# A change to a kernel

A Trainium2 kernel in raw Bass. Each change is traced through the code before it is run; then its result is given, and at the end why.

## The inputs

From the reference program:

~~~python
D_MODEL = 1024
BATCH = 1
SEQ = 512
DEPTH = 1
CHUNK = 64
LEFT_CHUNKS = 8
BAND = LEFT_CHUNKS + 1
EPS = 1e-5
D_FF = 2816
SSD_HEADS = 16
SSD_HEAD_DIM = 64
SSD_INNER = SSD_HEADS * SSD_HEAD_DIM
SSD_GROUPS = 2
SSD_STATE = 128
CONV_WIDTH = 4
CONV_DIM = SSD_INNER + 2 * SSD_GROUPS * SSD_STATE
ATT_HEADS = 8
ATT_HEAD_DIM = 64
ATT_INNER = ATT_HEADS * ATT_HEAD_DIM
MAX_REL = 256
MIX_WIDTH = SSD_INNER + ATT_INNER
PROJ_DIM = SSD_INNER + CONV_DIM + SSD_HEADS + 3 * ATT_INNER
DEPTH_2 = 2
PLE_DIM = 256
N_A_LAYERS = DEPTH_2 // 2
N_B_LAYERS = DEPTH_2 - N_A_LAYERS
GDN_HEADS = 8
GDN_HEAD_DIM = 128
GDN_WIDTH = GDN_HEADS * GDN_HEAD_DIM
GDN_CHUNK = 64
SB_HEADS = 8
SB_HEAD_DIM = 128
SB_WIDTH = SB_HEADS * SB_HEAD_DIM
SB_BLOCK = 128
FFN_HIDDEN = -(-8 * D_MODEL // (3 * 256)) * 256
EPS_2 = 1e-6
_drawn_inputs = setup_inputs
def setup_inputs(seed=0):
    out = dict(first_inputs(seed))
    for name, value in second_inputs(seed + 1).items():
        if name != "x":
            out[name + "_2"] = value
    return out
def setup_inputs(seed=0):
    import zlib
    import numpy as np
    out = dict(_drawn_inputs(seed))
    spreads = {}
    factors = {'ffn1_norm': 3.893,
     'ssd_norm': 3.308,
     'rel_bias': 8.0,
     'ffn2_norm': 6.852,
     'ln_mix_2': 3.123,
     'ln_ffn_2': 3.433,
     'ln_ple_2': 8.0,
     'gdn_norm_2': 5.903,
     'kv_norm_2': 5.655,
     'k_norm_2': 8.0,
     'sb_q_norm_2': 8.0}
    for name, (base, spread) in spreads.items():
        noise = np.random.default_rng([zlib.crc32(name.encode()), seed]).standard_normal(out[name].shape)
        drawn = base * np.exp(spread * noise) if base else spread * noise
        out[name] = __import__('jax').numpy.asarray(drawn.astype(out[name].dtype))
    for name, factor in factors.items():
        out[name] = (out[name] * factor).astype(out[name].dtype)
    return out
~~~

## The kernel

This version passes the check below. Parts that the changes do not touch are left out, as marked.

~~~python
from contextlib import ExitStack, contextmanager
import numpy as np
import concourse.bass as bass
from concourse import mybir
F32, F32R = mybir.dt.float32, mybir.dt.float32r
ALU, ACT, AX = mybir.AluOpType, mybir.ActivationFunctionType, mybir.AxisListType
P = 128
T = 512
NB = T // P
# ... lines 10 to 16 stand in the diff
REL = 256
GDN_HEADS = 8
EPS_1, EPS_2 = 1e-5, 1e-6
UNIT = 8 * P
W_SLOTS, RAW_SLOTS = 4, 2
# ... lines 22 to 25 left out
    plan, at = {}, 0
# ... lines 27 to 34 left out
COL, N_COL = column_plan()
LEVELS = (1, 2, 4, 8, 16, 32, 64)
MASKS = ["ident", "ones", "upper", "strict", "neg_tri", "neg_ones"] + [f"merge{b}" for b in LEVELS]
def constant_tiles():
    s, r = np.meshgrid(np.arange(P), np.arange(P), indexing="ij")
    tiles = [s == r, s >= 0, r >= s, r > s, -(s >= r).astype(np.float32), -np.ones((P, P))]
# ... lines 41 to 43 left out
class Walk:
    def __init__(self):
        self.unit = 0
        self.bank = 0
# ... lines 48 to 50 left out
        self.tiles = 0
        self.sums = 0
        self.norms = 0
        self.mids = 0
        self.gated = 0
        self.hups = 0
# ... lines 57 to 62 stand in the diff
        self.unit += count
        self.bank += count
        self.group ^= 1
        return at
    def square_layer(self, units):
        at = (self.unit, self.bank, self.group, self.prev_bank, self.squares)
# ... lines 69 to 74 left out
def each(eng, count, body, first=0, begin=0):
    at, end = begin + first, begin + count
    for u in range(begin, at):
        body(0, u)
    laps = (end - at) // 4
    if laps >= 2:
        with eng.Fori(0, laps) as i:
            for j in range(at, at + 4):
                body(i, j)
        at += laps * 4
    for u in range(at, end):
        body(0, u)
def tile_at(t, u):
    if isinstance(u, int):
        return t[:, u, :]
    return t[:, bass.ds(u, 1), :].rearrange("p a t -> p (a t)")
def col_at(t, u, n=1):
    return t[:, u:u + n] if isinstance(u, int) else t[:, bass.ds(u, n)]
FFN_UNITS = sum(2 * n + 2 * (n // 2) for n in HALVES)
AT_MIXER1 = FFN_UNITS
AT_MIXER2 = 2 * FFN_UNITS + 33 + 12
GATE_UNIT, OUT_UNIT = 25, 33
# ... lines 97 to 102 stand in the diff
    def place_of(item):
        return GATE_UNIT + item[1] if item[0] == "gate" else OUT_UNIT + 4 * item[1] + item[2]
    mixer2 = [24] + list(range(24)) + [place_of(item) for pair in FILLS + (TAIL2,) for item in pair]
# ... lines 106 to 112 left out
    order = list(range(count))
# ... lines 114 to 119 left out
        self.eng, self.sem, self.n, self.turn = eng, sem, 0, 0
# ... lines 121 to 136 left out
def build(nc, units, x_t, p_t, vectors, constants, rel_table, out_t):
    base = (nc.sbuf_base + 31) // 32 * 32
    limit = nc.sbuf_usable_end
    KB = 1024
    def place(name, at, shape, dtype=F32):
        size = int(np.prod(shape[1:])) * 4
        assert base + at + size <= limit, (name, base + at + size, limit)
        return nc.alloc_sbuf_tensor_at(name, shape, dtype, offset=base + at)
    with ExitStack() as ctx:
        def sem(name):
            return ctx.enter_context(nc.semaphore(name))
        raw = place("raw", 0, [P, RAW_SLOTS, UNIT])
        w_hi = place("w_hi", 8 * KB, [P, W_SLOTS, UNIT], F32R)
        w_lo = place("w_lo", 24 * KB, [P, W_SLOTS, UNIT], F32R)
        h = place("h", 40 * KB, [P, DK, T])
        x_hi = place("x_hi", 56 * KB, [P, DK, T], F32R)
        x_lo = place("x_lo", 72 * KB, [P, DK, T], F32R)
        mid_hi = place("mid_hi", 88 * KB, [P, 12, T], F32R)
        mid_lo = place("mid_lo", 112 * KB, [P, 12, T], F32R)
        rstd = place("rstd", 136 * KB, [P, T])
        sum_sq = place("sum_sq", 138 * KB, [P, T])
        sq = place("sq", 140 * KB, [P, 2, T])
        vec = place("vec", 144 * KB, [P, N_COL])
        assert N_COL <= 320
        const = place("const", 144 * KB + 1280, [P, len(MASKS), P])
        sel = place("sel", 144 * KB + 1280 + len(MASKS) * P * 4, [P, 40], F32R)
        XG, MID_HI, MID_LO = 56 * KB, 88 * KB, 112 * KB
        M = 152 * KB
        mask = {name: const[:, i, :] for i, name in enumerate(MASKS)}
# ... lines 166 to 172 stand in the diff
        r_fin = place("r_fin", MID_HI + 46 * KB, [P, T])
        qk = place("qk", M, [P, 8, T])
        v_tok = place("v_tok", M + 16 * KB, [P, NB, T])
        toep = place("toep", M + 24 * KB, [P, ATT_HEADS, T])
        bc = place("bc", M + 40 * KB, [P, 4, T])
        cs_row = place("cs_row", M + 48 * KB, [SSD_HEADS, T])
# ... lines 179 to 233 left out
        ps = ctx.enter_context(nc.psum_tensor("ps", [P, 8, T], F32))
# ... lines 235 to 237 left out
        s_w = [sem(f"unit_loaded_{i}") for i in range(RAW_SLOTS)]
        s_whi = sem("w_hi_ready")
        s_wlo = sem("w_lo_ready")
        s_used = sem("units_used")
        s_bank = sem("square_result_ready")
        s_free = sem("banks_free")
# ... lines 244 to 246 left out
        s_xlo = sem("x_lo_ready")
# ... lines 248 to 250 left out
        s_act1 = sem("gate_activated")
        s_prod = sem("gated_ready")
        s_mhi = sem("mid_hi_ready")
        s_mlo = sem("mid_lo_ready")
        s_dve = sem("vector_steps")
        s_act = sem("scalar_steps")
        s_hup = sem("h_updated")
        s_p = sem("p_loaded")
# ... lines 259 to 273 stand in the diff
            if w.norms == 0:
                pe.wait_ge(s_const2, 16)
            pe.wait_ge(s_sum, 8 * (w.norms + 1))
            nc.tensor.matmul(ps[:, bank, :], ones, sum_sq[:, :], start=True, stop=True).then_inc(s_msum, 1)
        def pe_column_layer(pe, w, count, after_first=None, x_hi=x_hi, x_lo=x_lo, sum_after=0):
            n0, b0, g = w.column_layer(count)
            def body(i, j):
                u, slot = i * 4 + j, (n0 + j) % W_SLOTS
                pe.wait_ge(s_wlo, n0 + u + 1)
                pe.wait_ge(s_free, b0 + u + 1)
                for k in range(DK):
                    if j == 0:
                        pe.wait_ge(s_xlo, w.tiles - DK + k + 1)
                    hi, lo = w_hi[:, slot, k * P:(k + 1) * P], w_lo[:, slot, k * P:(k + 1) * P]
                    out = ps[:, 4 * g + j % 4, :]
                    nc.tensor.matmul(out, hi, x_hi[:, k, :], start=(k == 0), stop=False)
                    nc.tensor.matmul(out, hi, x_lo[:, k, :], start=False, stop=False)
                    last = nc.tensor.matmul(out, lo, x_hi[:, k, :], start=False, stop=(k == DK - 1))
                last.then_inc(s_used, 1)
                if j == sum_after and after_first is not None:
                    after_first(4 * (g ^ 1))
            each(pe, count, body, first=sum_after + 1)
        def pe_square_half(pe, w, tiles, rhs, ready):
            n0, b0, g, prev, _ = w.square_layer(tiles // 2)
            for kp in range(tiles // 2):
                slot = (n0 + kp) % W_SLOTS
                pe.wait_ge(s_wlo, n0 + kp + 1)
                if kp == 0:
                    pe.wait_ge(s_free, prev + 4)
                for k2 in range(2):
                    k = 2 * kp + k2
                    ready(k)
                    r_hi, r_lo = rhs(k)
                    for m in range(4):
                        at = k2 * T + m * P
                        hi, lo = w_hi[:, slot, at:at + P], w_lo[:, slot, at:at + P]
                        out = ps[:, 4 * g + m, :]
                        nc.tensor.matmul(out, hi, r_hi, start=(k == 0), stop=False)
                        nc.tensor.matmul(out, hi, r_lo, start=False, stop=False)
                        last = nc.tensor.matmul(out, lo, r_hi, start=False, stop=(k == tiles - 1))
                        if k == tiles - 1 and m < 3:
                            last.then_inc(s_bank, 1)
                last.then_inc(s_used, 1)
        def wait_square(eng, layer, units_, m):
# ... lines 318 to 320 left out
            else:
                eng.wait_ge(s_used, n0 + units_)
        def act_round(act, i, n):
# ... lines 324 to 330 stand in the diff
            c = COL[gain][0] if gain else None
# ... lines 332 to 338 stand in the diff
                if squares:
                    if w.sums >= 2:
# ... lines 341 to 343 left out
                if gain == "final_mix":
# ... lines 345 to 347 left out
                    nc.scalar.activation(sq2[:, m % 2, :], h[:, m, :], ACT.Square, scale=vec[:, f:f + 1]).then_inc(s_sq2, 1)
        def dve_prep(dve, w, tiles, gain, squares=True, x_hi=x_hi, x_lo=x_lo):
            for m in tiles:
                if gain:
                    c = COL[gain][0] + m
                    dve.wait_ge(s_xhi, w.tiles + 1)
                    nc.vector.scalar_tensor_tensor(out=x_lo[:, m, :], in0=h[:, m, :], scalar=vec[:, c:c + 1],
                                                   in1=x_hi[:, m, :].bitcast(F32), op0=ALU.mult, op1=ALU.subtract).then_inc(s_xlo, 1)
                    w.tiles += 1
                if squares:
# ... lines 358 to 360 left out
                    else:
                        dve.wait_ge(s_sum, w.sums)
                        nc.vector.tensor_tensor(sum_sq[:, :], sum_sq[:, :], sq[:, m % 2, :], ALU.add).then_inc(s_sum, 1)
                    w.sums += 1
                if gain == "final_mix":
# ... lines 366 to 368 left out
                    else:
                        dve.wait_ge(s_sum2, m)
                        nc.vector.tensor_tensor(sum2[:, :], sum2[:, :], sq2[:, m % 2, :], ALU.add).then_inc(s_sum2, 1)
        def act_rstd(act, w, bank, eps):
            act.wait_ge(s_msum, w.norms + 1)
            nc.scalar.activation(rstd[:, :], ps[:, bank, :], ACT.Ln, bias=eps, scale=1.0 / D).then_inc(s_lnv, 1)
# ... lines 375 to 457 stand in the diff
                wait_square(dve, layer, units_, m)
                t = 4 * side + m
                nc.vector.scalar_tensor_tensor(out=h[:, t, :], in0=ps[:, 4 * layer[2] + m, :], scalar=scale, in1=h[:, t, :],
                                               op0=ALU.mult, op1=ALU.add).then_inc(s_free, 1)
                if prep and m:
                    dve_prep(dve, w, [t - 1], gain)
            if prep:
                dve_prep(dve, w, [4 * side + 3], gain)
# ... lines 466 to 489 left out
        s_col = sem("columns_ready")
        s_totp = sem("totals_in_psum")
# ... lines 492 to 498 stand in the diff
        s_dmin = sem("diagonal_exponents_ready")
        s_m = sem("decayed_cb_ready")
# ... lines 501 to 516 left out
        PAIR = {p_: n_ for n_, p_ in enumerate(pairs())}
# ... lines 518 to 520 left out
        def score_bank(ib):
            bank, at = ((1, 3 * P), (2, 0), (1, 0), (0, 0))[ib]
# ... lines 523 to 525 left out
        def pe_mixer1(pe, w):
            w.tiles += DK
            n0, b0, g = w.column_layer(9)
# ... lines 529 to 562 left out
            def values(p):
# ... lines 564 to 568 left out
                for a in range(NB):
                    first = PAIR[a, a]
# ... lines 571 to 589 left out
            def x_turn(m):
# ... lines 591 to 595 left out
                for a in range(NB):
                    last = nc.tensor.transpose(ps[:, XTURN, a * P:(a + 1) * P], xs[:, m, a * P:(a + 1) * P], ident)
# ... lines 598 to 604 stand in the diff
                    pe.wait_ge(s_conv, 11)
                else:
                    pe.wait_ge(s_dec, x - 1)
                nc.tensor.matmul(ps[:, SPREAD[x % 2], :], sel[0:64 + SSD_HEADS, x:x + 1].to_broadcast([64 + SSD_HEADS, P]), cs_parts[:, :],
                                 start=True, stop=True).then_inc(s_csb, 1)
            def y_pair(m):
                bank = Y_BANK[m % 2]
                pe.wait_ge(s_m, 2 * m + 2)
                pe.wait_ge(s_xdt, m + 1)
                if m == 0:
                    pe.wait_ge(s_mlo, mids + 4)
# ... lines 616 to 619 left out
                for a in range(NB):
                    for j in range(2):
                        slot, rows = (2 * m + j) % 4, slice(64 * j, 64 * j + 64)
                        last = nc.tensor.matmul(ps[rows, bank, a * P:(a + 1) * P], xdt[:, slot, a, :], decay[:, slot, a, :],
                                                start=(a == 0), stop=(a == NB - 1), skip_group_check=True)
                    for j in range(2):
                        slot, rows = (2 * m + j) % 4, slice(64 * j, 64 * j + 64)
# ... lines 627 to 1083 left out
        N_QKV = 25
# ... lines 1085 to 1139 left out
        LEVEL, MOVED, SETUP, SPARE = (1, 2), (3, 0), (4, 5), (6, 7)
# ... lines 1141 to 1144 left out
        SUM_BANK = (4, 5, 6, 7)
# ... lines 1146 to 1166 left out
        def level_out(j, part, b, c=None, side=None):
# ... lines 1168 to 1424 left out
        def act_mixer2(act, w, gain):
            n0, b0, g = w.column_layer(N_QKV)
            act_ahead(act, n0, 0, 0)
            act.wait_ge(s_msum, w.norms + 1)
            nc.scalar.activation(r_fin[:, :], ps[:, 4, :], ACT.Ln, bias=EPS_1, scale=1.0 / D).then_inc(s_lnv, 1)
# ... lines 1430 to 1438 stand in the diff
                x = 2 * p + j
                act.wait_ge(s_gbc, x + 1)
# ... lines 1441 to 1447 left out
                nc.scalar.activation(wide(gw["eg"][j]), ps[:, SETUP[j], :], ACT.Exp).then_inc(s_gem, 1)
            def norms(b):
# ... lines 1450 to 1452 left out
                scale = (128.0, 128.0 * EPS_2) if b < 2 else (1.0, EPS_2)
                bank = SUM_BANK[2 * (b % 2)]
# ... lines 1455 to 1579 left out
            layers = [w.square_layer(2), w.square_layer(2)]
# ... lines 1581 to 1589 left out
            for side in range(2):
                act_round(act, 0, n_t + 2 + side + AHEAD)
                act_prep(act, w, range(4 * side, 4 * side + 4), gain, lambda m: act.wait_ge(s_free, layers[side][1] + m % 4 + 5))
        def dve_mixer2(dve, w, ch, gain):
            n0, b0, g = w.column_layer(N_QKV)
            ch.step(nc.vector.memset(g_row[:, :], 0.0))
            nc.vector.memset(g_parts[:, :].bitcast(F32), 0.0)
            dve.wait_ge(s_rfin, 1)
            dve.wait_ge(s_msum2, 1)
# ... lines 1599 to 1605 stand in the diff
            wc = COL["gdn_conv"][0]
            def conv_tile(c, u, begin=0, end=5):
                out, cv = ps[:, u % 4, :], cv2[:, c % 4, :]
                tap = lambda q: vec[:, wc + 4 * c + q:wc + 4 * c + q + 1]
                if begin == 0:
                    dve.wait_ge(s_used, n0 + u + 1)
# ... lines 1612 to 1637 left out
                nc.vector.tensor_tensor(wide(gw["at"][j]), ps[:, SETUP[j], :], wide(gw["dm"][j]), ALU.mult).then_inc(s_gin, 1)
# ... lines 1639 to 1820 left out
        def pool_mixer2(pool, w, split_to):
# ... lines 1822 to 1837 left out
            for p in range(4):
                for n in range(6):
# ... lines 1840 to 1863 left out
                    if n == 5:
                        split_to(first + AHEAD + 3 * p + 2)
            split_to(first + AHEAD + 12)
            w.unit += 12
            w.square_layer(2)
            w.square_layer(2)
        s_gact = sem("embedding_gate_activated")
# ... lines 1871 to 1877 stand in the diff
            w.norms += 1
        def act_embed(act, w, gain):
            w.plo += 2
# ... lines 1881 to 1883 left out
            n0, b0, g = w.column_layer(8)
            act_ahead(act, n0, 0, 0)
            act_rstd(act, w, 4 * (g ^ 1), EPS_2)
            for u in range(8):
                if u:
                    act_ahead(act, n0, 0, u)
                act.wait_ge(s_free, b0 + u + 5)
                nc.scalar.activation(ff_gate[:, u % 2, :], ff_gate[:, u % 2, :], ACT.Sigmoid).then_inc(s_gact, 1)
                if gain is not None:
                    if u:
                        act_prep(act, w, [u - 1], gain, lambda m: act.wait_ge(s_hup, w.hups + m + 1), x_hi=mid_hi)
# ... lines 1895 to 1897 left out
        def dve_embed(dve, w, ch, gain):
# ... lines 1899 to 1904 left out
            n0, b0, g = w.column_layer(8)
# ... lines 1906 to 2323 left out
        def _(sp):
            def load(i, n, at=None):
                at = n if at is None else at
                unit = units[at] if isinstance(i, int) else units[bass.ds(i * 2 + at, 1), :, :].rearrange("a p n -> (a p) n")
                sp.dma_start(raw[:, n % 2, :], unit).then_inc(s_w[n % 2], 16)
            sp.dma_start(vec[:, :], vectors[:, :]).then_inc(s_const, 16)
            load(0, 0)
            for part in range(4):
                rows = slice(2 * part * P, 2 * (part + 1) * P)
                sp.dma_start(h[:, 2 * part:2 * part + 2, :], x_t[rows, :].rearrange("(k p) t -> p k t", p=P)).then_inc(s_x[part], 16)
                if part == 1:
                    load(0, 1)
            sp.wait_ge(s_wlo, 1)
# ... lines 2337 to 2357 stand in the diff
                sp.dma_start(out_t[rows, :].rearrange("(k p) t -> p k t", p=P), h[:, 2 * part:2 * part + 2, :]).then_inc(s_out, 16)
            sp.wait_ge(s_out, 64)
        @block.gpsimd
        def _(pool):
# ... lines 2362 to 2373 stand in the diff
                    w.column_layer(2 * tiles)
                    w.square_layer(tiles // 2)
# ... lines 2376 to 2380 left out
            ffn_walk()
            split_to(NREAL + AHEAD)
# ... lines 2383 to 2391 stand in the diff
            pe_mixer2(pe, w)
            pe_ffn(pe, w)
# ... lines 2394 to 2399 left out
        def _(act):
# ... lines 2401 to 2403 left out
            act_prep(act, w, range(4), "ffn1_norm", lambda m: act.wait_ge(s_x[m // 2], 16), squares=False)
            act_round(act, 0, 1)
# ... lines 2406 to 2442 stand in the diff
    from concourse import mybir as _mybir
    from concourse.bass_utils import run_bass_kernel_spmd as _run
# ... lines 2445 to 2453 left out
    def ffn_units(gate, up, down):
        parts, at = [], 0
        for tiles in HALVES:
            cols = slice(at * P, (at + tiles) * P)
# ... lines 2458 to 2481 left out
    vec = np.zeros((P, N_COL), np.float32)
    def put(name, block):
        at, n = COL[name]
# ... lines 2485 to 2512 left out
~~~

## The check

Each version is built for the chip and then run in the instruction-level simulator with its race detector on. The run must end, and the outputs must be finite and agree with the reference within bounds. A version can fail by a data race, a semaphore race, a deadlock, NaN or inf, wrong values, a read of memory that it has not written, or a refusal by the build. The simulator fills memory that was never written with NaN and refuses most reads of bytes that still belong to an earlier tile. The race detector takes semaphore waits and drains, with what follows from them, as order. Queue order serves between TensorE's matmuls and transposes, except in the row-tile case below; on another engine it does not order a compute instruction's write after an earlier compute instruction's read, whatever the distance. It also counts as data races, when nothing orders them, two engines on one PSUM bank and 32-partition quadrant, reads included; two matmuls from different row tiles of one tiling mode into one bank and quadrant; and two Pool instructions in which different Q7 cores both read or both write the same 16 partitions, the cores being counted from each operand's start partition. A wait on an engine's compute instruction covers its earlier compute instructions. Most reads of SBUF or PSUM bytes last written under another tensor's name are refused, padding included.

## Change 1, to the kernel above

~~~diff
--- before.py
+++ after.py
@@ -10,7 +10,9 @@
 D = 1024
 DK = D // P
 D_FF = 2816
-HALVES = (12, 10)
+HALVES = (6, 6, 6, 4)
+STRASSEN = (((4,), (0, 2, 4), (0, 2, 4), (0, 2)),) + (((2, 4), (0, 2, 4), (0, 2, 4), (0, 2)),) * 3
+HT = T // 2
 CONV = 4
 SSD_HEADS, SSD_DIM = 16, 64
 ATT_HEADS, ATT_DIM = 8, 64
@@ -57,6 +59,7 @@
         self.plo = 0
         self.batches = 0
         self.squared = 0
+        self.ffn = 0
     def column_layer(self, count):
         at = (self.unit, self.bank, self.group)
         self.prev_bank = self.bank
@@ -97,6 +100,17 @@
 FILLS = ((("gate", 0), ("gate", 1), ("gate", 2)), (("gate", 3), ("gate", 4), ("gate", 5)),
          (("out", 0, 0), ("out", 1, 0), ("gate", 6)), (("gate", 7), ("out", 0, 1), ("out", 1, 1)))
 AT_MIXER3 = AT_MIXER2 + 41 + FFN_UNITS + 10
+FFN_AT = (0, AT_MIXER1 + 45, AT_MIXER2 + 41, AT_MIXER3 + 32)
+def strassen_units():
+    gates = []
+    for start, layers in zip(FFN_AT, STRASSEN):
+        n = start
+        for tiles, picked in zip(HALVES, layers):
+            gates += [n + 2 * t for t in picked]
+            n += 3 * tiles
+    return gates
+S_GATES = strassen_units()
+S_OF = {n + side: x for x, n in enumerate(S_GATES) for side in range(2)}
 SB_FILLS = ((("v", 0), ("v", 1)), (("v", 2), ("v", 3)), (("out", 0, 0), ("out", 1, 0)), (("out", 0, 1), ("out", 1, 1)))
 TAIL2 = (("out", 0, 2), ("out", 1, 2), ("out", 0, 3), ("out", 1, 3))
 def unit_order(count):
@@ -166,7 +180,15 @@
         ident, ones = mask["ident"], mask["ones"]
         ff_gate = place("ff_gate", M, [P, 2, T])
         ff_up = place("ff_up", M + 4 * KB, [P, 2, T])
-        p_f = place("p_f", M + 8 * KB, [P, 2, T])
+        p_f = place("p_f", M + 48 * KB, [P, 2, T])
+        x_part = place("x_part", M, [P, 8, HT])
+        t_at = ((M + 8 * KB, M + 12 * KB), (MID_HI + 12 * KB, MID_LO + 12 * KB))
+        t_sum = [[place(f"t_sum{r}{i}", at, [P, 2, T]) for i, at in enumerate(t_at[r])] for r in range(2)]
+        t_lo = [[place(f"t_lo{r}{i}", at, [P, 2, T], F32R) for i, at in enumerate(t_at[r])] for r in range(2)]
+        t_hi = [place(f"t_hi{r}", M + (16 + 8 * r) * KB, [P, 4, T], F32R) for r in range(2)]
+        sx_sum = place("sx_sum", M + 32 * KB, [P, 4, 4, HT])
+        sx_lo = place("sx_lo", M + 32 * KB, [P, 4, 4, HT], F32R)
+        sx_hi = [place(f"sx_hi{i}", at + 16 * KB, [P, 2, 4, HT], F32R) for i, at in enumerate((MID_HI, MID_LO))]
         p_part = place("p_part", M + 16 * KB, [P, DK, T])
         sq2 = place("sq2", M + 16 * KB, [P, 2, T])
         sum2 = place("sum2", MID_HI + 44 * KB, [P, T])
@@ -259,15 +281,19 @@
         s_phi = sem("p_hi_ready")
         s_plo = sem("p_lo_ready")
         s_out = sem("out_written")
-        s_zero = sem("zeros_ready")
-        s_fold = sem("final_and_mix_gains_multiplied")
+        s_begun = sem("zeros_gains_and_selectors_ready")
         s_sq2 = sem("final_squares_ready")
         s_sum2 = sem("final_squares_summed")
         s_msum2 = sem("final_sum_over_features_ready")
-        s_rfin = sem("final_rstd_ready")
+        s_rfin = sem("final_rstd_and_mix_rstd_steps")
         s_var2 = sem("final_variance_ready")
-        s_ln2 = sem("final_log_variance_ready")
-        s_rmix = sem("mix_rstd_ready")
+        s_xpart = sem("x_parts_and_their_sums_hi_ready")
+        s_xsum = sem("x_sums_and_their_lo_ready")
+        s_tsum = sem("weight_sums_ready")
+        s_thi = sem("weight_sums_hi_ready")
+        s_tlo = sem("weight_sums_lo_ready")
+        s_prd = sem("strassen_products_ready")
+        s_sv = sem("strassen_steps")
         N_UNITS = units.shape[0]
         NREAL = N_UNITS - 4
         def pe_norm_sum(pe, w, bank):
@@ -324,7 +350,13 @@
             act.wait_ge(s_w[n % RAW_SLOTS], i * 32 + 16 * (n // RAW_SLOTS + 1))
             if n >= W_SLOTS:
                 act.wait_ge(s_used, i * 4 + (n + 1 - W_SLOTS))
-            nc.scalar.activation(w_hi[:, n % W_SLOTS, :], raw[:, n % RAW_SLOTS, :], ACT.Copy).then_inc(s_whi, 1)
+            begin = T if n - 1 in S_GATES else 0
+            nc.scalar.activation(w_hi[:, n % W_SLOTS, begin:], raw[:, n % RAW_SLOTS, begin:], ACT.Copy).then_inc(s_whi, 1)
+            if begin:
+                x = S_OF[n]
+                for part in range(2):
+                    act.wait_ge(s_tsum, 4 * x + 3 + part)
+                    nc.scalar.activation(t_hi[x % 2][:, 2 * part:2 * part + 2, :], t_sum[x % 2][part][:, :, :], ACT.Copy).then_inc(s_thi, 1)
         def act_ahead(act, n0, i, j):
             act_round(act, i, n0 + j + AHEAD)
         def act_prep(act, w, tiles, gain, ready, squares=True, x_hi=x_hi):
@@ -332,7 +364,7 @@
             for m in tiles:
                 ready(m)
                 if gain == "final_mix" and m == 0:
-                    act.wait_ge(s_fold, 1)
+                    act.wait_ge(s_begun, 2)
                 if gain:
                     nc.scalar.activation(x_hi[:, m, :], h[:, m, :], ACT.Copy, scale=vec[:, c + m:c + m + 1]).then_inc(s_xhi, 1)
                     w.tiles += 1
@@ -375,83 +407,257 @@
             act.wait_ge(s_lnv, w.norms + 1)
             nc.scalar.activation(rstd[:, :], rstd[:, :], ACT.Exp, scale=-0.5).then_inc(s_rstd, 1)
             w.norms += 1
+        def pe_strassen(pe, x, n, need, lent, g):
+            a, b, c = ps[:, 4 * g, 0:HT], ps[:, 4 * g + 1, 0:HT], ps[:, 4 * (g ^ 1) + 3, 0:HT]
+            gate, up, r = n % W_SLOTS, (n + 1) % W_SLOTS, x % 2
+            def product(out, slot, at, moving, start, done):
+                for k in range(4):
+                    cols = slice((at + k) * P, (at + k + 1) * P)
+                    hi, lo = w_hi[:, slot, cols], w_lo[:, slot, cols]
+                    m_hi, m_lo = moving(k)
+                    nc.tensor.matmul(out, hi, m_hi, start=(start and k == 0), stop=False, skip_group_check=True)
+                    nc.tensor.matmul(out, hi, m_lo, start=False, stop=False, skip_group_check=True)
+                    last = nc.tensor.matmul(out, lo, m_hi, start=False, stop=(k == 3), skip_group_check=True)
+                last.then_inc(done, 1)
+            def sum_product(out, i, moving, start):
+                for k in range(4):
+                    cols = slice(k * P, (k + 1) * P)
+                    hi, lo = t_hi[r][:, i, cols], t_lo[r][i // 2][:, i % 2, cols]
+                    m_hi, m_lo = moving(k)
+                    nc.tensor.matmul(out, hi, m_hi, start=(start and k == 0), stop=False, skip_group_check=True)
+                    nc.tensor.matmul(out, hi, m_lo, start=False, stop=False, skip_group_check=True)
+                    last = nc.tensor.matmul(out, lo, m_hi, start=False, stop=(k == 3), skip_group_check=True)
+                last.then_inc(s_prd, 1)
+            def plain(k0, begin):
+                return lambda k: (x_hi[:, k0 + k, begin:begin + HT], x_lo[:, k0 + k, begin:begin + HT])
+            def summed(i):
+                return lambda k: (sx_hi[k // 2][:, k % 2, i, :], sx_lo[:, k, i, :])
+            pe.wait_ge(s_wlo, n + 1)
+            pe.wait_ge(s_free, need)
+            product(a, gate, 0, plain(0, 0), True, s_prd)
+            pe.wait_ge(s_tlo, 2 * x + 1)
+            pe.wait_ge(s_free, need + 1)
+            sum_product(b, 1, summed(1), True)
+            pe.wait_ge(s_free, lent)
+            sum_product(c, 0, summed(0), True)
+            pe.wait_ge(s_tlo, 2 * x + 2)
+            pe.wait_ge(s_sv, 7 * x + 2)
+            sum_product(b, 2, summed(2), False)
+            product(a, gate, 4, plain(4, 0), False, s_used)
+            pe.wait_ge(s_sv, 7 * x + 3)
+            sum_product(b, 3, plain(4, HT), False)
+            pe.wait_ge(s_wlo, n + 2)
+            pe.wait_ge(s_sv, 7 * x + 4)
+            product(c, up, 4, summed(3), False, s_used)
         def pe_ffn(pe, w, sum_after=0):
             for half, tiles in enumerate(HALVES):
                 if half == 0:
                     w.tiles += DK
-                    pe_column_layer(pe, w, 2 * tiles, lambda bank: pe_norm_sum(pe, w, bank), sum_after=sum_after)
-                    w.norms += 1
-                else:
-                    pe_column_layer(pe, w, 2 * tiles)
+                n0, b0, g = w.column_layer(2 * tiles)
+                picked = STRASSEN[w.ffn][half]
+                for t in range(tiles):
+                    if t in picked:
+                        x = S_OF[n0 + 2 * t]
+                        if half == 0:
+                            pe.wait_ge(s_xsum, 15 * w.ffn + 15)
+                        pe_strassen(pe, x, n0 + 2 * t, b0 + 2 * t + 1, b0 + max(2 * t + 2, 4), g)
+                        continue
+                    for u in (2 * t, 2 * t + 1):
+                        slot = (n0 + u) % W_SLOTS
+                        pe.wait_ge(s_wlo, n0 + u + 1)
+                        pe.wait_ge(s_free, b0 + u + 1)
+                        for k in range(DK):
+                            if half == 0 and u == 0:
+                                pe.wait_ge(s_xlo, w.tiles - DK + k + 1)
+                            hi, lo = w_hi[:, slot, k * P:(k + 1) * P], w_lo[:, slot, k * P:(k + 1) * P]
+                            out = ps[:, 4 * g + u % 4, :]
+                            nc.tensor.matmul(out, hi, x_hi[:, k, :], start=(k == 0), stop=False)
+                            nc.tensor.matmul(out, hi, x_lo[:, k, :], start=False, stop=False)
+                            last = nc.tensor.matmul(out, lo, x_hi[:, k, :], start=False, stop=(k == DK - 1))
+                        last.then_inc(s_used, 1)
+                        if half == 0 and u == sum_after:
+                            pe_norm_sum(pe, w, 4 * (g ^ 1))
+                            w.norms += 1
                 mids = w.mids
+                pe.wait_ge(s_free, b0 + 2 * picked[-1] + 6)
                 for side in range(2):
                     pe_square_half(pe, w, tiles, lambda k: (mid_hi[:, k, :], mid_lo[:, k, :]),
                                    lambda k: pe.wait_ge(s_mlo, mids + k + 1))
                 w.mids += tiles
-        def act_ffn(act, w, eps, gain, load_p=None, early=0):
+            w.ffn += 1
+        def act_x_parts(act, w, own):
+            c = COL[own][0]
+            for k in range(4):
+                nc.scalar.activation(x_part[:, 2 * k, :], h[:, k, 0:HT], ACT.Copy, scale=vec[:, c + k:c + k + 1]).then_inc(s_xpart, 1)
+                nc.scalar.activation(x_part[:, 2 * k + 1, :], h[:, 4 + k, HT:T], ACT.Copy, scale=vec[:, c + 4 + k:c + 5 + k]).then_inc(s_xpart, 1)
+        def act_x_sums(act, w):
+            for i in range(2):
+                act.wait_ge(s_xsum, 15 * w.ffn + 9 + 2 * i + 2)
+                nc.scalar.activation(sx_hi[i][:, :, :, :].rearrange("p a b t -> p (a b t)"),
+                                     sx_sum[:, 2 * i:2 * i + 2, :, :].rearrange("p a b t -> p (a b t)"), ACT.Copy).then_inc(s_xpart, 1)
+        def act_ffn(act, w, eps, own, gain, load_p=None, late=False):
+            act_x_parts(act, w, own)
             for half, tiles in enumerate(HALVES):
                 n0, b0, g = w.column_layer(2 * tiles)
-                ahead = early if half == 0 else 0
-                for u in range(ahead):
-                    act_ahead(act, n0, 0, u)
+                picked = STRASSEN[w.ffn][half]
+                ahead = 0
                 if half == 0:
-                    act_rstd(act, w, 4 * (g ^ 1), eps)
+                    ahead = 3
+                    act_ahead(act, n0, 0, 0)
+                    act_x_sums(act, w)
+                    act_ahead(act, n0, 0, 1)
+                    if late:
+                        act_ahead(act, n0, 0, 2)
+                        act_rstd(act, w, 4 * (g ^ 1), eps)
+                    else:
+                        act_rstd(act, w, 4 * (g ^ 1), eps)
+                        act_ahead(act, n0, 0, 2)
                     if load_p is not None:
                         act.dma_start(p_f[:, :, :], p_t[load_p].rearrange("(k p) t -> p k t", p=P)).then_inc(s_p, 16)
                 mids, gated = w.mids, w.gated
-                def body(i, j):
-                    if j >= ahead:
-                        act_ahead(act, n0, i, j)
-                    pair, done = j // 2 % 2, i * 2 + j // 2
-                    if j % 2 == 0:
-                        act.wait_ge(s_free, i * 4 + (b0 + j + 5))
-                        nc.scalar.activation(ff_gate[:, pair, :], ff_gate[:, pair, :], ACT.Silu).then_inc(s_act1, 1)
-                    else:
-                        act.wait_ge(s_prod, gated + done + 1)
-                        nc.scalar.activation(tile_at(mid_hi, done), ff_up[:, pair, :], ACT.Copy).then_inc(s_mhi, 1)
-                each(act, 2 * tiles, body, first=max(1, ahead))
-                if half == 1 and load_p is not None:
+                for t in range(tiles):
+                    pair = t % 2
+                    if 2 * t >= ahead:
+                        act_ahead(act, n0, 0, 2 * t)
+                    act.wait_ge(s_free, b0 + 2 * t + 5)
+                    nc.scalar.activation(ff_gate[:, pair, :], ff_gate[:, pair, :], ACT.Silu).then_inc(s_act1, 1)
+                    if 2 * t + 1 >= ahead:
+                        act_ahead(act, n0, 0, 2 * t + 1)
+                    act.wait_ge(s_prod, gated + t + 1)
+                    product = ps[:, 4 * (g ^ 1) + 3, :] if t in picked else ff_up[:, pair, :]
+                    nc.scalar.activation(mid_hi[:, t, :], product, ACT.Copy).then_inc(s_mhi, 1)
+                if half == 3 and load_p is not None:
                     act.wait_ge(s_p, 16 * (w.plo // 2 + 1))
                     for k in range(2):
-                        nc.scalar.activation(mid_hi[:, 10 + k, :], p_f[:, k, :], ACT.Copy).then_inc(s_phi, 1)
+                        nc.scalar.activation(mid_hi[:, 4 + k, :], p_f[:, k, :], ACT.Copy).then_inc(s_phi, 1)
                 w.mids += tiles
                 w.gated += tiles
                 for side in range(2):
                     layer = w.square_layer(tiles // 2)
                     for kp in range(tiles // 2):
                         act_ahead(act, layer[0], 0, kp)
-                    if half == 1:
+                    if half == 3:
                         act_prep(act, w, range(4 * side, 4 * side + 4), gain,
                                  lambda m: act.wait_ge(s_free, layer[1] + m % 4 + 5))
-        def dve_ffn(dve, w, scale, gain, split_p=False):
+            w.ffn += 1
+        def dve_weight_sums(dve, x):
+            n, r = S_GATES[x], x % 2
+            gate, up = raw[:, n % RAW_SLOTS, :], raw[:, (n + 1) % RAW_SLOTS, :]
+            t1, t2 = t_sum[r][0][:, 0, :], t_sum[r][0][:, 1, :]
+            t3, t4 = t_sum[r][1][:, 0, :], t_sum[r][1][:, 1, :]
+            for unit in (n, n + 1):
+                dve.wait_ge(s_w[unit % RAW_SLOTS], 16 * (unit // RAW_SLOTS + 1))
+            if x >= 2:
+                dve.wait_ge(s_used, S_GATES[x - 2] + 2)
+            nc.vector.tensor_tensor(t1, up[:, 0:T], gate[:, 0:T], ALU.subtract).then_inc(s_tsum, 1)
+            nc.vector.tensor_tensor(t3, up[:, 0:T], up[:, T:2 * T], ALU.subtract).then_inc(s_tsum, 1)
+            dve.wait_ge(s_tsum, 4 * x + 1)
+            nc.vector.tensor_tensor(t2, up[:, T:2 * T], t1, ALU.subtract).then_inc(s_tsum, 1)
+            dve.wait_ge(s_tsum, 4 * x + 3)
+            nc.vector.tensor_tensor(t4, gate[:, T:2 * T], t2, ALU.subtract).then_inc(s_tsum, 1)
+        def dve_x_sums(dve, w, own):
+            c, f = COL[own][0], w.ffn
+            for k in range(4):
+                dve.wait_ge(s_xpart, 10 * f + 2 * k + 2)
+                gain = vec[:, c + k:c + k + 1]
+                nc.vector.scalar_tensor_tensor(out=sx_sum[:, k, 0, :], in0=h[:, k, HT:T], scalar=gain, in1=x_part[:, 2 * k + 1, :],
+                                               op0=ALU.mult, op1=ALU.add).then_inc(s_xsum, 1)
+                nc.vector.scalar_tensor_tensor(out=sx_sum[:, k, 2, :], in0=h[:, k, HT:T], scalar=gain, in1=x_part[:, 2 * k, :],
+                                               op0=ALU.mult, op1=ALU.subtract).then_inc(s_xsum, 1)
+            dve.wait_ge(s_xsum, 15 * f + 8)
+            nc.vector.tensor_tensor(sx_sum[:, :, 1, :], sx_sum[:, :, 0, :], x_part[:, 0:8:2, :], ALU.subtract).then_inc(s_xsum, 1)
+            dve.wait_ge(s_xsum, 15 * f + 9)
+            for k in range(4):
+                nc.vector.scalar_tensor_tensor(out=sx_sum[:, k, 3, :], in0=h[:, 4 + k, 0:HT], scalar=vec[:, c + 4 + k:c + 5 + k],
+                                               in1=sx_sum[:, k, 1, :], op0=ALU.mult, op1=ALU.subtract).then_inc(s_xsum, 1)
+        def dve_x_sums_lo(dve, w):
+            for i in range(2):
+                dve.wait_ge(s_xpart, 10 * w.ffn + 8 + i + 1)
+                nc.vector.tensor_tensor(sx_lo[:, 2 * i:2 * i + 2, :, :].rearrange("p a b t -> p (a b t)"),
+                                        sx_sum[:, 2 * i:2 * i + 2, :, :].rearrange("p a b t -> p (a b t)"),
+                                        sx_hi[i][:, :, :, :].rearrange("p a b t -> p (a b t)").bitcast(F32), ALU.subtract).then_inc(s_xsum, 1)
+        def dve_ffn(dve, w, scale, own, gain, split_p=False):
+            dve_x_sums(dve, w, own)
             for half, tiles in enumerate(HALVES):
                 n0, b0, g = w.column_layer(2 * tiles)
+                picked = STRASSEN[w.ffn][half]
                 if half == 0:
                     dve.wait_ge(s_rstd, w.norms + 1)
                     w.norms += 1
                 mids, gated = w.mids, w.gated
-                def body(i, j):
-                    u, pair, done = i * 4 + j, j // 2 % 2, i * 2 + j // 2
+                def plain(t):
+                    pair, u = t % 2, 2 * t
                     dve.wait_ge(s_used, n0 + u + 1)
-                    if j % 2 == 0:
-                        nc.vector.tensor_tensor(ff_gate[:, pair, :], ps[:, 4 * g + j % 4, :], rstd[:, :], ALU.mult).then_inc(s_free, 1)
+                    nc.vector.tensor_tensor(ff_gate[:, pair, :], ps[:, 4 * g + u % 4, :], rstd[:, :], ALU.mult).then_inc(s_free, 1)
+                    if half == 0 and t == picked[0] - 2:
+                        dve_weight_sums(dve, S_OF[n0 + 2 * picked[0]])
+                    if half == 0 and t == 0:
+                        dve_x_sums_lo(dve, w)
+                    dve.wait_ge(s_used, n0 + u + 2)
+                    nc.vector.tensor_tensor(ff_up[:, pair, :], ps[:, 4 * g + u % 4 + 1, :], rstd[:, :], ALU.mult).then_inc(s_free, 1)
+                    dve.wait_ge(s_act1, gated + t + 1)
+                    dve.wait_ge(s_free, b0 + u + 6)
+                    nc.vector.tensor_tensor(ff_up[:, pair, :], ff_up[:, pair, :], ff_gate[:, pair, :], ALU.mult).then_inc(s_prod, 1)
+                def plain_lo(t):
+                    dve.wait_ge(s_mhi, mids + t + 1)
+                    nc.vector.tensor_tensor(mid_lo[:, t, :], ff_up[:, t % 2, :], mid_hi[:, t, :].bitcast(F32), ALU.subtract).then_inc(s_mlo, 1)
+                def strassen_first(t):
+                    x = S_OF[n0 + 2 * t]
+                    a, b = ps[:, 4 * g, 0:HT], ps[:, 4 * g + 1, 0:HT]
+                    p1, u2 = ff_gate[:, 0, 0:HT], ff_up[:, 0, 0:HT]
+                    dve.wait_ge(s_prd, 5 * x + 1)
+                    nc.vector.tensor_copy(p1, a).then_inc(s_sv, 1)
+                    dve.wait_ge(s_prd, 5 * x + 2)
+                    dve.wait_ge(s_sv, 7 * x + 1)
+                    nc.vector.tensor_tensor(u2, b, p1, ALU.add).then_inc(s_sv, 1)
+                def strassen_rest(t):
+                    n = n0 + 2 * t
+                    x = S_OF[n]
+                    b, c, d, e = ps[:, 4 * g + 1, 0:HT], ps[:, 4 * (g ^ 1) + 3, 0:HT], ps[:, 4 * (g ^ 1) + 3, HT:T], ps[:, 4 * g, HT:T]
+                    gate, up = ps[:, 4 * g, :], ps[:, 4 * (g ^ 1) + 3, :]
+                    p1, u2, u3 = ff_gate[:, 0, 0:HT], ff_up[:, 0, 0:HT], ff_up[:, 0, HT:T]
+                    dve.wait_ge(s_prd, 5 * x + 4)
+                    nc.vector.tensor_tensor(u3, b, p1, ALU.add).then_inc(s_sv, 1)
+                    dve.wait_ge(s_sv, 7 * x + 3)
+                    nc.vector.tensor_tensor(d, c, u3, ALU.add).then_inc(s_sv, 1)
+                    if t + 2 in picked:
+                        dve_weight_sums(dve, x + 1)
+                    dve.wait_ge(s_prd, 5 * x + 5)
+                    nc.vector.tensor_tensor(e, b, p1, ALU.add).then_inc(s_sv, 1)
+                    dve.wait_ge(s_sv, 7 * x + 5)
+                    nc.vector.tensor_tensor(ff_gate[:, 0, :], gate, rstd[:, :], ALU.mult).then_inc(s_free, 1)
+                    dve.wait_ge(s_used, n + 2)
+                    nc.vector.tensor_tensor(c, c, u2, ALU.add).then_inc(s_sv, 1)
+                    dve.wait_ge(s_sv, 7 * x + 6)
+                    nc.vector.tensor_tensor(up, up, rstd[:, :], ALU.mult).then_inc(s_sv, 1)
+                    dve.wait_ge(s_act1, gated + t + 1)
+                    dve.wait_ge(s_sv, 7 * x + 7)
+                    nc.vector.tensor_tensor(up, up, ff_gate[:, 0, :], ALU.mult).then_inc(s_prod, 1)
+                    dve.wait_ge(s_mhi, mids + t + 1)
+                    nc.vector.tensor_tensor(mid_lo[:, t, :], up, mid_hi[:, t, :].bitcast(F32), ALU.subtract).then_inc(s_mlo, 1)
+                    dve.wait_ge(s_mlo, mids + t + 1)
+                    dve.sem_inc(s_free, 1)
+                for t in range(tiles):
+                    if t in picked:
+                        strassen_first(t)
+                        if t and t - 1 not in picked:
+                            plain_lo(t - 1)
+                        strassen_rest(t)
                     else:
-                        nc.vector.tensor_tensor(ff_up[:, pair, :], ps[:, 4 * g + j % 4, :], rstd[:, :], ALU.mult).then_inc(s_free, 1)
-                        dve.wait_ge(s_act1, gated + done + 1)
-                        dve.wait_ge(s_free, b0 + u + 5)
-                        nc.vector.tensor_tensor(ff_up[:, pair, :], ff_up[:, pair, :], ff_gate[:, pair, :], ALU.mult).then_inc(s_prod, 1)
-                        dve.wait_ge(s_mhi, mids + done + 1)
-                        nc.vector.tensor_tensor(tile_at(mid_lo, done), ff_up[:, pair, :], tile_at(mid_hi, done).bitcast(F32),
-                                                ALU.subtract).then_inc(s_mlo, 1)
-                each(dve, 2 * tiles, body)
-                if half == 1 and split_p:
+                        plain(t)
+                        if t + 1 not in picked:
+                            plain_lo(t)
+                if half == 3 and split_p:
                     dve.wait_ge(s_phi, w.plo + 2)
                     for k in range(2):
-                        nc.vector.tensor_tensor(mid_lo[:, 10 + k, :], p_f[:, k, :], mid_hi[:, 10 + k, :].bitcast(F32), ALU.subtract).then_inc(s_plo, 1)
+                        nc.vector.tensor_tensor(mid_lo[:, 4 + k, :], p_f[:, k, :], mid_hi[:, 4 + k, :].bitcast(F32), ALU.subtract).then_inc(s_plo, 1)
                 w.mids += tiles
                 w.gated += tiles
                 for side in range(2):
-                    dve_add_to_h(dve, w, tiles // 2, side, scale, gain, half == 1)
+                    dve_add_to_h(dve, w, tiles // 2, side, scale, gain, half == 3)
+                    if side == 0 and half < 3:
+                        dve_weight_sums(dve, S_OF[n0 + 3 * tiles])
+            w.ffn += 1
         def dve_add_to_h(dve, w, units_, side, scale, gain, prep=True):
             layer = w.square_layer(units_)
             for m in range(4):
@@ -492,7 +698,6 @@
         s_tot = sem("totals_ready")
         s_bias = sem("decay_biases_ready")
         s_csb = sem("cumsum_broadcast")
-        s_sel = sem("row_selectors_ready")
         s_csp = sem("cumsum_parts_ready")
         s_gpt = sem("gdn_row_parts_ready")
         s_dec = sem("decay_ready")
@@ -598,7 +803,7 @@
                 last.then_inc(s_xtp, 1)
             def broadcast(x):
                 if x == 0:
-                    pe.wait_ge(s_sel, 1)
+                    pe.wait_ge(s_begun, 3)
                     pe.wait_ge(s_csp, 3)
                     pe.wait_ge(s_pt, 24)
                 elif x == 1:
@@ -1430,9 +1635,9 @@
             act.wait_ge(s_lnv, w.norms + 1)
             nc.scalar.activation(r_fin[:, :], r_fin[:, :], ACT.Exp, scale=-0.5).then_inc(s_rfin, 1)
             act.wait_ge(s_var2, 2)
-            nc.scalar.activation(rstd[:, :], rstd[:, :], ACT.Ln, bias=EPS_2, scale=1.0 / D).then_inc(s_ln2, 1)
-            act.wait_ge(s_ln2, 1)
-            nc.scalar.activation(rstd[:, :], rstd[:, :], ACT.Exp, scale=-0.5).then_inc(s_rmix, 1)
+            nc.scalar.activation(rstd[:, :], rstd[:, :], ACT.Ln, bias=EPS_2, scale=1.0 / D).then_inc(s_rfin, 1)
+            act.wait_ge(s_rfin, 2)
+            nc.scalar.activation(rstd[:, :], rstd[:, :], ACT.Exp, scale=-0.5).then_inc(s_rfin, 1)
             w.norms += 1
             ch = w.act_steps
             def decays(p, j):
@@ -1599,7 +1804,7 @@
             nc.vector.tensor_tensor(rstd[:, :], ps[:, 5, :], r_fin[:, :], ALU.mult).then_inc(s_var2, 1)
             dve.wait_ge(s_var2, 1)
             nc.vector.tensor_tensor(rstd[:, :], rstd[:, :], r_fin[:, :], ALU.mult).then_inc(s_var2, 1)
-            dve.wait_ge(s_rmix, 1)
+            dve.wait_ge(s_rfin, 3)
             nc.vector.tensor_tensor(rstd[:, :], rstd[:, :], r_fin[:, :], ALU.mult).then_inc(s_rstd, 1)
             w.norms += 1
             dve.wait_ge(s_rstd, w.norms)
@@ -1871,7 +2076,7 @@
         def pe_embed(pe, w):
             for side in range(2):
                 plo = w.plo
-                pe_square_half(pe, w, 2, lambda k: (mid_hi[:, 10 + k, :], mid_lo[:, 10 + k, :]), lambda k: pe.wait_ge(s_plo, plo + k + 1))
+                pe_square_half(pe, w, 2, lambda k: (mid_hi[:, 4 + k, :], mid_lo[:, 4 + k, :]), lambda k: pe.wait_ge(s_plo, plo + k + 1))
             w.plo += 2
             w.tiles += DK
             pe_column_layer(pe, w, 8, lambda bank: pe_norm_sum(pe, w, bank))
@@ -2337,21 +2542,11 @@
             load(0, 2)
             sp.dma_start(const[:, :, :], constants[:, :, :]).then_inc(s_const2, 16)
             order = unit_order(N_UNITS)
-            n = 3
-            while n < N_UNITS:
-                run = 1
-                while n + run < N_UNITS and order[n + run] == order[n] + run:
-                    run += 1
-                if run >= 8:
-                    with sp.Fori(0, run // 2) as i:
-                        for j in (n, n + 1):
-                            sp.wait_ge(s_wlo, i * 2 + (j - 1))
-                            load(i, j, order[j])
-                    n += run // 2 * 2
-                else:
-                    sp.wait_ge(s_wlo, n - 1)
-                    load(0, n, order[n])
-                    n += 1
+            for n in range(3, N_UNITS):
+                sp.wait_ge(s_wlo, n - 1)
+                if n - 2 in S_OF:
+                    sp.wait_ge(s_tsum, 4 * S_OF[n - 2] + 4)
+                load(0, n, order[n])
             for part in range(4):
                 sp.wait_ge(s_hup, 16 + 2 * (part + 1))
                 rows = slice(2 * part * P, 2 * (part + 1) * P)
@@ -2362,12 +2557,17 @@
             w = Walk()
             pool_at = [0]
             def split_to(end):
-                n0 = pool_at[0]
-                def body(i, j):
-                    n = n0 + j
-                    pool.wait_ge(s_whi, i * 4 + (n + 1))
-                    nc.gpsimd.tensor_tensor(w_lo[:, n % W_SLOTS, :], raw[:, n % RAW_SLOTS, :], w_hi[:, n % W_SLOTS, :].bitcast(F32), ALU.subtract).then_inc(s_wlo, 1)
-                each(pool, end - n0, body)
+                for n in range(pool_at[0], end):
+                    begin = T if n - 1 in S_GATES else 0
+                    pool.wait_ge(s_whi, n + 1)
+                    nc.gpsimd.tensor_tensor(w_lo[:, n % W_SLOTS, begin:], raw[:, n % RAW_SLOTS, begin:], w_hi[:, n % W_SLOTS, begin:].bitcast(F32),
+                                            ALU.subtract).then_inc(s_wlo, 1)
+                    if begin:
+                        x = S_OF[n]
+                        for part in range(2):
+                            pool.wait_ge(s_thi, 2 * x + part + 1)
+                            nc.gpsimd.tensor_tensor(t_lo[x % 2][part][:, :, :], t_sum[x % 2][part][:, :, :],
+                                                    t_hi[x % 2][:, 2 * part:2 * part + 2, :].bitcast(F32), ALU.subtract).then_inc(s_tlo, 1)
                 pool_at[0] = end
             def ffn_walk():
                 for tiles in HALVES:
@@ -2383,9 +2583,9 @@
         @block.tensor
         def _(pe):
             w = Walk()
-            pe.wait_ge(s_zero, 1)
+            pe.wait_ge(s_begun, 1)
             for _ in range(4):
-                nc.tensor.matmul(ps[:, 7, :], ff_up[:, 0, 0:P], ff_up[:, 0, :], start=True, stop=True)
+                nc.tensor.matmul(ps[:, 7, :], p_f[:, 0, 0:P], p_f[:, 0, :], start=True, stop=True)
             pe_ffn(pe, w, 2)
             pe_mixer1(pe, w)
             pe_ffn(pe, w)
@@ -2406,37 +2606,37 @@
             act_prep(act, w, range(4, 8), "ffn1_norm", lambda m: act.wait_ge(s_x[m // 2], 16), squares=False)
             act_round(act, 0, 2)
             act_prep(act, w, range(8), None, lambda m: None)
-            act_ffn(act, w, EPS_1, "mix_norm", early=2)
+            act_ffn(act, w, EPS_1, "ffn1_norm", "mix_norm", late=True)
             act_mixer1(act, w, "ffn2_norm")
-            act_ffn(act, w, EPS_1, "final_mix")
+            act_ffn(act, w, EPS_1, "ffn2_norm", "final_mix")
             act_mixer2(act, w, "ln_ffn0")
-            act_ffn(act, w, EPS_2, "ln_ple0", 0)
+            act_ffn(act, w, EPS_2, "ln_ffn0", "ln_ple0", 0)
             act_embed(act, w, "kv_norm")
             act_mixer3(act, w, "ln_ffn1")
-            act_ffn(act, w, EPS_2, "ln_ple1", 1)
+            act_ffn(act, w, EPS_2, "ln_ffn1", "ln_ple1", 1)
             act_embed(act, w, None)
         @block.vector
         def _(dve):
             w = Walk()
             ch = Chain(dve, s_dve)
-            nc.vector.memset(ff_up[:, 0, :], 0.0).then_inc(s_zero, 1)
+            nc.vector.memset(p_f[:, 0, :], 0.0).then_inc(s_begun, 1)
             for b in range(4):
                 nc.vector.memset(rcol[:, b:b + 1], 0.0).then_inc(s_free, 1)
             dve.wait_ge(s_const, 16)
             dve_prep(dve, w, range(8), "ffn1_norm", squares=False)
             dve_prep(dve, w, range(8), None)
             a_, b_, c_ = (COL[name][0] for name in ("final_norm", "ln_mix0", "final_mix"))
-            nc.vector.tensor_tensor(vec[:, c_:c_ + 8], vec[:, a_:a_ + 8], vec[:, b_:b_ + 8], ALU.mult).then_inc(s_fold, 1)
+            nc.vector.tensor_tensor(vec[:, c_:c_ + 8], vec[:, a_:a_ + 8], vec[:, b_:b_ + 8], ALU.mult).then_inc(s_begun, 1)
             dve.wait_ge(s_const2, 16)
-            nc.vector.tensor_tensor(sel[:, :], ident[:, 0:40], ident[:, 64:104], ALU.add).then_inc(s_sel, 1)
-            dve_ffn(dve, w, 0.5, "mix_norm")
+            nc.vector.tensor_tensor(sel[:, :], ident[:, 0:40], ident[:, 64:104], ALU.add).then_inc(s_begun, 1)
+            dve_ffn(dve, w, 0.5, "ffn1_norm", "mix_norm")
             dve_mixer1(dve, w, ch, "ffn2_norm")
-            dve_ffn(dve, w, 0.5, "final_mix")
+            dve_ffn(dve, w, 0.5, "ffn2_norm", "final_mix")
             dve_mixer2(dve, w, ch, "ln_ffn0")
-            dve_ffn(dve, w, 1.0, "ln_ple0", True)
+            dve_ffn(dve, w, 1.0, "ln_ffn0", "ln_ple0", True)
             dve_embed(dve, w, ch, "kv_norm")
             dve_mixer3(dve, w, ch, "ln_ffn1")
-            dve_ffn(dve, w, 1.0, "ln_ple1", True)
+            dve_ffn(dve, w, 1.0, "ln_ffn1", "ln_ple1", True)
             dve_embed(dve, w, ch, None)
 def kernel(**inputs):
     import concourse.bacc as _bacc
~~~

### Trace

1. Hunks in order.
   - `HALVES` becomes (6, 6, 6, 4); `STRASSEN` picks tiles, and `HT` is 256.
   - `Walk` gains `ffn`; `FFN_AT`, `S_GATES` and `S_OF` are new.
   - `p_f` moves to M+48 KB. New tensors are `x_part`, `t_sum`/`t_lo` (shared bytes), `t_hi`, `sx_sum`/`sx_lo` (shared bytes) and `sx_hi`.
   - Five semaphores go and eight come.
   - `act_round` and `split_to` handle half an up unit plus `t_hi`/`t_lo`.
   - `pe_strassen`, `pe_ffn`, `act_ffn` and `dve_ffn` are rewritten over banks 4g, 4g+1 and 4(g^1)+3.
   - `s_sel`, `s_rmix` and `s_ln2` fold into `s_begun` and `s_rfin`; embed uses mid slots 4, 5.
   - The SP loop is unrolled with an `s_tsum` wait; callers pass the gain names.

2. Unit numbering. A half takes 2·6+3+3 = 18 = 3·6 units, and the last takes 8+2+2 = 12. The total is 66, equal to 3·(12+10), so `FFN_UNITS` keeps its value. `AT_MIXER1 + 45` agrees with the 33+12 in `AT_MIXER2`; 41 is 25+12+4. The 32 of the third mixer rests on lines left out.

3. Algebra. Let g0, g1, u0, u1 be weight halves and B11, B12, B21, B22 the x blocks.
   - t1 = u0−g0, t2 = u1−t1, t3 = u0−u1, t4 = g1−t2.
   - sx0 = B12+B22, sx1 = sx0−B11, sx2 = B12−B11, sx3 = B21−sx1.
   - `a` ends as g0·B11+g1·B21, the gate's left half.
   - `d` = g0B11+t2·sx1+t3·sx2+t1·sx0: B11 cancels, B12 keeps u0, B22 keeps u1. Correct.
   - `e` replaces the t1 term by t4·B22 and gives g0B12+g1B22. Final `c` gives u0B11+u1B21, the B12 and B22 terms cancelling.
   - Indices match: `t_hi[:, 0..3]` holds t1, t2, t3, t4, and `t_lo[r][i // 2][:, i % 2]` selects the same.

4. Accumulation bits. Does DVE reading mid-group, or writing `d` beside `c`, lose a partial sum? The Trainium skill's PSUM page says only TensorE changes the bits and a later matmul without `first_mm` accumulates. No other start=True falls in those banks between: the norm sum is in 4(g^1), plain tiles are odd and use 4g+2 and 4g+3. The sums survive.

5. Bank collisions.
   - DVE copies `a` at `s_prd` 5x+1; PE returns to `a` only after `s_sv` 7x+2.
   - `u2` reads `b` after 5x+2; PE's next write to `b` waits on 7x+2.
   - `u3` reads `b` at 5x+4; PE's third `b` product waits on 7x+3.
   - `d` reads and writes bank c; PE's `up` product waits on 7x+4, which is `d`.
   - `e` goes into bank a after 5x+5, which follows the second `a` product in PE order.
   - ACT reads `up` after `s_prod`; DVE reads it again after `s_mhi`.

   `s_sv` counts seven per tile: p1, u2, u3, d, e, c, up. No pair is open.

6. Bank reuse. For t=2, `need` = b0+5 is the free of u=0 and need+1 the free of u=1. `lent` at t=0 is b0+4, all four banks of the preceding square layer. At t=4 it is b0+10 = 4+b0+6, tile 2's second increment. Where tile 2 is itself picked, that increment is `dve.sem_inc(s_free, 1)` behind `dve.wait_ge(s_mlo, mids + t + 1)`, so both readers of bank c have finished. Before the squares, `pe.wait_ge(s_free, b0 + 2 * picked[-1] + 6)` covers the last borrowed bank.

7. Shared bytes. `x_part` lies on M..M+8 KB, under `ff_gate` and `ff_up`. May plain(0) overwrite it under a pending DVE read? The ninth sum is its last reader, and `dve.wait_ge(s_xsum, 15 * f + 9)` precedes the writes.
   - `t_at[1]` is mid slots 6 and 7 and `sx_hi` is slots 8 to 11; FFN mids use only 0 to 5.
   - `t_lo` overwrites `t_sum` only after `s_thi`, so ACT has read it.
   - `sq2` lies on `t_hi[0]`, but final_mix prep comes after the last half's squares, behind every Strassen product.
   - `s_xsum` is 8+1+4+2 = 15 and `s_xpart` 8+2 = 10, matching the bases.

8. DVE write after read. `u2` writes `ff_up[:, 0]`, read earlier by `plain_lo(0)`. plain(1) waits `s_free` on its own later `ff_up` write, which covers `plain_lo(0)`. p1 over `ff_gate[:, 0]` follows an `s_mhi` wait, hence the earlier `s_prod`. `ff_gate` over p1 waits for 7x+5. The deferred `plain_lo(t - 1)` uses pair 1, while Strassen uses pair 0.

9. Raw slots. DVE reads raw of n and n+1. Could SP refill early? `if n - 2 in S_OF` waits for `4 * S_OF[n - 2] + 4`, the last of the four sums, before loads n+2 and n+3. `x >= 2` waits `S_GATES[x - 2] + 2`, so PE has finished with the same parity of `t_sum` and `t_hi`. The first half of `w_hi` for an up unit is not rewritten, and the `up` product reads only columns from T on.

10. Deadlock. The opening rounds 0, 1, 2 followed by `act_ahead(…, 0)` suggest AHEAD = 3.
    - FFN 1: the up unit n0+5 is round `act_ahead(2)`, which waits for sums that DVE makes in plain(0) after `s_rstd`. The non-late branch runs `act_rstd` first, so no cycle.
    - FFN 0: picked 4, gate unit 8; sums in plain(2) need unit 9 loaded, hence unit 7 split, which is j=4 before ACT waits in tile 2.
    - Middle: sums for n+4 in `strassen_rest` need round n+3, issued before the silu wait of that tile.
    - Half boundary: sums follow side 0's add; ACT needs them in side 1's kp=1, and side 1's own units were split during side 0.
    - Last half: `half < 3` prevents a prefetch into a mixer.

11. Merged semaphores. `s_begun` has three DVE increments in program order: memset, fold, sel; waits 1, 2, 3 match. `s_rfin` has three ACT increments; DVE waits for 1 then 3. One engine makes each set, so no foreign increment can meet those waits.

12. Embed slots. Mid slots 4, 5 now also fall under the embed's `x_hi=mid_hi` writes. Those wait on `s_hup`, which follows a column unit PE runs after the p squares. Half 2's reads of slots 4, 5 end before half 3's columns. `p_f` spans M+48 to M+52 KB, where `cs_row` lies too; other mixer tenants there are left out, but `p_f`'s DMA follows `act_rstd`.

13. Operand rules. Each two-input PSUM instruction has one PSUM input and one SBUF input, Pool touches SBUF only, and outputs into PSUM are fp32. The semaphore total cannot be formed from the printed lines.

14. Weighing. No fault was found. The riskiest new access is the borrowed bank 4(g^1)+3, shared by PE, ACT and DVE; the `s_mlo` wait before `dve.sem_inc(s_free, 1)` together with PE's `lent` wait closes it. Residual risk lies in unseen mixer buffers and in builder limits. The forecast is a pass.

Verdict before the run: it passes the check (chance of passing: 77 in 100).

### Result

The version failed with a data race.

~~~text
RaceCondition: Single-core race (core 0)
WRITE(t_lo10_73) without proper synchronization with prior op READ(t_sum10_69) which is DVE instruction #80, but this WRITE is only synchronized with DVE instructions through #79.
Prior Instruction I-20521 : DVE TensorTensor wait:S[weight_sums_ready]>=7 out=[dt.float32@t_sum11_70_set+512:[[1024, 128], [1, 512]]] in=[dt.float32@raw_49_set+512:[[2048, 128], [1, 512]], dt.float32@t_sum10_69_set+512:[[1024, 128], [1, 512]]] op=AluOpType.subtract  update:S[weight_sums_ready]++1
Current Instruction I-1122 :  PL TensorTensor wait:S[weight_sums_hi_ready]>=3 out=[dt.float32r@t_lo10_73_set:[[1024, 128], [1, 1024]]] in=[dt.float32@t_sum10_69_set:[[1024, 128], [1, 1024]], dt.float32@t_hi1_76_set:[[2048, 128], [1, 1024]]] op=AluOpType.subtract  update:S[weight_sums_lo_ready]++1
~~~

## Trying a fix

Pool's write of `t_lo10` is not ordered after DVE instruction #80, which reads `t_sum10` on the same bytes. In `dve_weight_sums` with x = 1, the prior instruction's wait for 7 is `4 * x + 3`: it is t4, `gate[:, T:2 * T]` minus t2, and t2 lies in `t_sum[1][0]`. ACT's part 0 waits with `4 * x + 3 + part` for the same 7, so its copy may raise `s_thi` to 3 while t4 still reads. Pool waits for that 3 (`2 * x + part + 1`) and writes over t2. ACT's part 0 wait sets this off. Pool must follow t4, the fourth `s_tsum` step. Waiting for `4 * x + 4` in ACT before either copy orders it through `s_thi`. Part 1 is already covered, and `sx_lo` follows the DVE readers through `s_xsum` and `s_xpart`.

~~~diff
--- before.py
+++ after.py
@@ -355,6 +355,6 @@
             if begin:
                 x = S_OF[n]
+                act.wait_ge(s_tsum, 4 * x + 4)
                 for part in range(2):
-                    act.wait_ge(s_tsum, 4 * x + 3 + part)
                     nc.scalar.activation(t_hi[x % 2][:, 2 * part:2 * part + 2, :], t_sum[x % 2][part][:, :, :], ACT.Copy).then_inc(s_thi, 1)
         def act_ahead(act, n0, i, j):
~~~

Both ACT copies now follow t4, so Pool's wait on `s_thi` carries t4's read of t2 into its order. No count changes. DVE goes from t2 to t4 waiting only for its own `s_tsum` step, and ACT already had to reach `4 * x + 4` before part 1, so no deadlock is added. What remains is a second fault hidden by this early stop, most likely where the new buffers share bytes with mixer code left out. Chance of passing: 80 in 100.

The patched version passed the check.

The run confirms that ACT's part 0 wait set off this race and that nothing was hidden behind it in the check; the patched version was not run on a chip. The patch cures the fault. It gives up the overlap of ACT's first copy with the t4 sum, two reads that could have run side by side. A wait for that sum in front of Pool's part 0 subtraction would keep the overlap.

## Why change 1 failed

The rule is the check's own: a write must be ordered after every earlier read of its bytes. A wait on `s_thi` carries what ACT had waited for, and DVE's later increments are not part of that. Before the change no such cover was needed here: `raw`, `w_hi` and `w_lo` have bytes of their own, and Pool overwrote nothing that DVE still read.

On the chip nothing orders these two accesses, and the Trainium skill's overview calls unsynced access a real hazard. If Pool came first, t4 would be built from the low parts. By its timing formulas the DVE sum takes about 0.69 µs and ACT's copy about 1.04 µs, so DVE would normally finish first, though Pool's `w_lo` subtraction could hold the shared port. Whether a chip would show wrong values was not tested.

The trace in hindsight. Step 7 went wrong: "`t_lo` overwrites `t_sum` only after `s_thi`, so ACT has read it." It took ACT for the last reader, beside Pool's own input. Step 3 had already written t4 = g1−t2, a DVE read of the same half tensor. Setting that line beside the two waits released by the third sum would have shown the gap.

Step 9 quoted the `4 * S_OF[n - 2] + 4` wait, but that orders SP's raw loads, not Pool.

x = 0 is likely spared because, with the AHEAD of 3 that step 10 inferred, ACT reaches that round after `s_prod` of tile 2, which follows the sums on DVE. x = 1 is issued after side 0's add, where no such wait intervenes. Step 10 visited that boundary for deadlock only.

Step 4's "plain tiles are odd" is also false for half 0: `STRASSEN` leaves tile 0 plain there, and tile 2 as well in FFN 0, and these use 4g and 4g+1. It did no harm, because `pe_strassen` issues all products of one tile with no plain tile between them.

To carry over. When a change writes one tensor over the bytes of another, list every reader of the old tensor on every engine, including later instructions of its own producer, and find the wait or drain, direct or carried through another engine, that orders the write after each reader's completion. A wait on a consumer released by an earlier count does not cover a producer's last read, unless another wait of that consumer before it does.
